# FFN stage: which waits the final normalise step takes before it writes an output home

A Trainium2 kernel in raw Bass, reviewed for correctness before it was run.

## The reference

~~~python
import math
import jax, jax.numpy as jnp
from jax import lax
import numpy as np
D_MODEL = 1024
BATCH = 1
SEQ = 2048
DEPTH = 1
DEC_BATCH = 8
DEC_SEQ = 8
PAST_LEN = 1024
PAGE_SIZE = 128
D_MIX = D_MODEL
H_M = 5
HD_M = 128
D_M = H_M * HD_M
H_A = 6
HD_A = 64
D_A = H_A * HD_A
CONV_W = 4
MLSTM_CHUNK = 64
DILATED_PATTERNS = ((128, 1), (512, 4), (2048, 16))
MAX_WINDOW = 2048
D_FF = ((8 * D_MODEL + 767) // 768) * 256
N_IN = 4 * D_M + 2 * H_M + 3 * D_A
EPS = 1e-6
kernel_name = "hymba_mlstm_dilated_swa_decoder_step"
def rms_norm(x, g):
    xf = x.astype(jnp.float32)
    y = xf * lax.rsqrt(jnp.mean(xf * xf, axis=-1, keepdims=True) + EPS)
    return (y * g.astype(jnp.float32)).astype(x.dtype)
def alibi_slopes():
    return 2.0 ** (-8.0 * jnp.arange(1, H_A + 1, dtype=jnp.float32) / H_A)
def causal_conv(u, buf, w):
    T = u.shape[1]
    cat = jnp.concatenate([buf.astype(u.dtype), u], axis=1)
    out = sum(cat[:, i:i + T] * w[i] for i in range(CONV_W))
    return out, cat[:, T:]
def mlstm_chunkwise(q, k, v, ig, lf, C0, n0, m0):
    B, T, H, D = q.shape
    lc = math.gcd(T, MLSTM_CHUNK)
    nc = T // lc
    f32 = jnp.float32
    def chunks(a):
        a = a.astype(f32)
        return jnp.swapaxes(a.reshape((B, nc, lc) + a.shape[2:]), 0, 1)
    causal = jnp.tril(jnp.ones((lc, lc), dtype=bool))
    def step(carry, inp):
        C, n, m = carry
        qc, kc, vc, ic, fc = inp
        b = jnp.swapaxes(jnp.cumsum(fc, axis=1), 1, 2)
        ih = jnp.swapaxes(ic, 1, 2)
        dlog = jnp.where(causal, b[..., :, None] - b[..., None, :] + ih[..., None, :], -jnp.inf)
        inter = b + m[..., None]
        mt = jnp.maximum(inter, jnp.max(dlog, axis=-1))
        s = jnp.einsum('bthd,bshd->bhts', qc, kc) * jnp.exp(dlog - mt[..., None])
        e_inter = jnp.exp(inter - mt)
        num = jnp.einsum('bhts,bshd->bhtd', s, vc) + e_inter[..., None] * jnp.einsum('bhvk,bthk->bhtv', C, qc)
        den = jnp.sum(s, axis=-1) + e_inter * jnp.einsum('bhk,bthk->bht', n, qc)
        h = num / jnp.maximum(jnp.abs(den), jnp.exp(-mt))[..., None]
        b_last = b[..., -1]
        wlog = b_last[..., None] - b + ih
        m_new = jnp.maximum(b_last + m, jnp.max(wlog, axis=-1))
        w = jnp.exp(wlog - m_new[..., None])
        decay = jnp.exp(b_last + m - m_new)
        C_new = decay[..., None, None] * C + jnp.einsum('bhs,bshv,bshk->bhvk', w, vc, kc)
        n_new = decay[..., None] * n + jnp.einsum('bhs,bshk->bhk', w, kc)
        return (C_new, n_new, m_new), jnp.swapaxes(h, 1, 2)
    init = (C0.astype(f32), n0.astype(f32), m0.astype(f32))
    (C, n, m), hs = lax.scan(step, init, (chunks(q), chunks(k), chunks(v), chunks(ig), chunks(lf)))
    h = jnp.swapaxes(hs, 0, 1).reshape(B, T, H, D)
    return h, C, n, m
def combine_patterns(outs, lses):
    w = jax.nn.softmax(jnp.stack(lses, axis=0), axis=0)
    return jnp.sum(w[..., None] * jnp.stack(outs, axis=0), axis=0)
def dilated_attention_prompt(q, k, v, slopes):
    B, S, H, D = q.shape
    f32 = jnp.float32
    scale = HD_A ** -0.5
    outs, lses = [], []
    for win, dil in DILATED_PATTERNS:
        nw = win // dil
        L = S // dil
        nb = -(-L // nw)
        lp = nb * nw
        def to_blocks(a):
            a = jnp.transpose(a.reshape(B, L, dil, H, D), (0, 2, 1, 3, 4))
            a = jnp.pad(a, ((0, 0), (0, 0), (0, lp - L), (0, 0), (0, 0)))
            return a.reshape(B, dil, nb, nw, H, D)
        qb, kb, vb = to_blocks(q), to_blocks(k), to_blocks(v)
        pad_prev = ((0, 0), (0, 0), (1, 0), (0, 0), (0, 0), (0, 0))
        kc = jnp.concatenate([jnp.pad(kb, pad_prev)[:, :, :-1], kb], axis=3)
        vc = jnp.concatenate([jnp.pad(vb, pad_prev)[:, :, :-1], vb], axis=3)
        qi = jnp.arange(nw)[:, None]
        ki = jnp.arange(2 * nw)[None, :]
        dist = qi + nw - ki
        band = (dist >= 0) & (dist <= nw)
        valid = band[None] & ((jnp.arange(nb)[:, None, None] > 0) | (ki[None] >= nw))
        bias = -slopes[:, None, None] * (dist * dil).astype(f32)[None]
        s = jnp.einsum('brnqhd,brnkhd->brnhqk', qb, kc).astype(f32) * scale + bias
        s = jnp.where(valid[:, None], s, -jnp.inf)
        mx = jnp.max(s, axis=-1, keepdims=True)
        p = jnp.exp(s - mx)
        den = jnp.sum(p, axis=-1)
        o = jnp.einsum('brnhqk,brnkhd->brnqhd', p, vc.astype(f32)) / jnp.moveaxis(den, 3, 4)[..., None]
        lse = jnp.moveaxis(mx[..., 0] + jnp.log(den), 3, 4)
        o = jnp.transpose(o.reshape(B, dil, lp, H, D)[:, :, :L], (0, 2, 1, 3, 4)).reshape(B, S, H, D)
        lse = jnp.transpose(lse.reshape(B, dil, lp, H)[:, :, :L], (0, 2, 1, 3)).reshape(B, S, H)
        outs.append(o)
        lses.append(lse)
    return combine_patterns(outs, lses)
def dilated_attention_sample(q, k_all, v_all, slopes):
    B, T, H, D = q.shape
    f32 = jnp.float32
    scale = HD_A ** -0.5
    wb = k_all.shape[1] - T
    outs, lses = [], []
    for win, dil in DILATED_PATTERNS:
        nw = win // dil
        j = jnp.arange(nw + 1)
        idx = wb + jnp.arange(T)[:, None] - j[None, :] * dil
        valid = idx >= 0
        idx = jnp.maximum(idx, 0)
        kg = k_all[:, idx]
        vg = v_all[:, idx]
        bias = -slopes[:, None, None] * (j * dil).astype(f32)[None, None, :]
        s = jnp.einsum('bthd,btjhd->bhtj', q, kg).astype(f32) * scale + bias
        s = jnp.where(valid, s, -jnp.inf)
        mx = jnp.max(s, axis=-1, keepdims=True)
        p = jnp.exp(s - mx)
        den = jnp.sum(p, axis=-1)
        o = jnp.einsum('bhtj,btjhd->bthd', p, vg.astype(f32)) / jnp.swapaxes(den, 1, 2)[..., None]
        lse = jnp.swapaxes(mx[..., 0] + jnp.log(den), 1, 2)
        outs.append(o)
        lses.append(lse)
    return combine_patterns(outs, lses)
def hybrid_layer(x, params, conv_buf, C0, n0, m0, kv_past):
    (g_mix_pre, g_mix_post, g_ffn_pre, g_ffn_post, w_in, b_gates, w_conv, g_mh,
     w_out, w_gate, w_up, w_down) = params
    B, T, _ = x.shape
    f32 = jnp.float32
    a = rms_norm(x, g_mix_pre)
    z = a @ w_in
    cuts = [2 * D_M, 3 * D_M, 4 * D_M, 4 * D_M + 2 * H_M,
            4 * D_M + 2 * H_M + D_A, 4 * D_M + 2 * H_M + 2 * D_A]
    qk_pre, v_m, o_m, gates, q_a, k_a, v_a = jnp.split(z, cuts, axis=-1)
    qk, new_conv = causal_conv(qk_pre, conv_buf, w_conv)
    qk = jax.nn.silu(qk)
    q_m = qk[..., :D_M].reshape(B, T, H_M, HD_M)
    k_m = qk[..., D_M:].reshape(B, T, H_M, HD_M) * (HD_M ** -0.5)
    gates = gates.astype(f32) + b_gates.astype(f32)
    h_m, C, n, m = mlstm_chunkwise(q_m, k_m, v_m.reshape(B, T, H_M, HD_M),
                                   gates[..., :H_M], jax.nn.log_sigmoid(gates[..., H_M:]),
                                   C0, n0, m0)
    h_m = rms_norm(h_m.astype(x.dtype), g_mh.reshape(H_M, HD_M)).reshape(B, T, D_M)
    h_m = jax.nn.sigmoid(o_m) * h_m
    q_a = q_a.reshape(B, T, H_A, HD_A)
    k_a = k_a.reshape(B, T, H_A, HD_A)
    v_a = v_a.reshape(B, T, H_A, HD_A)
    slopes = alibi_slopes()
    if kv_past is None:
        h_a = dilated_attention_prompt(q_a, k_a, v_a, slopes)
        kv_new = jnp.stack([k_a, v_a], axis=2)[:, T - min(MAX_WINDOW, T):]
    else:
        k_all = jnp.concatenate([kv_past[:, :, 0].astype(k_a.dtype), k_a], axis=1)
        v_all = jnp.concatenate([kv_past[:, :, 1].astype(v_a.dtype), v_a], axis=1)
        h_a = dilated_attention_sample(q_a, k_all, v_all, slopes)
        kv_new = jnp.stack([k_a, v_a], axis=2)
    mix = jnp.concatenate([h_m, h_a.astype(x.dtype).reshape(B, T, D_A)], axis=-1) @ w_out
    x = x + rms_norm(mix, g_mix_post)
    hf = rms_norm(x, g_ffn_pre)
    f = (jax.nn.silu(hf @ w_gate) * (hf @ w_up)) @ w_down
    x = x + rms_norm(f, g_ffn_post)
    return x, kv_new, C, n, m, new_conv
def setup_inputs(seed: int = 0) -> dict:
    key = jax.random.key(seed)
    ks = jax.random.split(key, 24)
    f32 = jnp.float32
    wb = min(MAX_WINDOW, PAST_LEN)
    def nrm(k, shape, s=1.0):
        return s * jax.random.normal(k, shape, f32)
    return {
        "x_prompt": nrm(ks[0], (BATCH, SEQ, D_MODEL)),
        "x_sample": nrm(ks[1], (DEC_BATCH, DEC_SEQ, D_MODEL)),
        "cache_kv": nrm(ks[2], (DEPTH, DEC_BATCH, wb, 2, H_A, HD_A)),
        "state_C": nrm(ks[3], (DEPTH, DEC_BATCH, H_M, HD_M, HD_M), 0.05),
        "state_n": nrm(ks[4], (DEPTH, DEC_BATCH, H_M, HD_M), 0.1),
        "state_m": nrm(ks[5], (DEPTH, DEC_BATCH, H_M), 0.5),
        "state_conv": nrm(ks[6], (DEPTH, DEC_BATCH, CONV_W - 1, 2 * D_M)),
        "g_mix_pre": 1.0 + nrm(ks[7], (DEPTH, D_MODEL), 0.02),
        "g_mix_post": 1.0 + nrm(ks[8], (DEPTH, D_MODEL), 0.02),
        "g_ffn_pre": 1.0 + nrm(ks[9], (DEPTH, D_MODEL), 0.02),
        "g_ffn_post": 1.0 + nrm(ks[10], (DEPTH, D_MODEL), 0.02),
        "w_in": nrm(ks[11], (DEPTH, D_MODEL, N_IN), D_MODEL ** -0.5),
        "b_gates": jnp.concatenate(
            [nrm(ks[12], (DEPTH, H_M), 0.1),
             jnp.linspace(3.0, 6.0, H_M, dtype=f32)[None] + nrm(ks[13], (DEPTH, H_M), 0.1)], axis=-1),
        "w_conv": nrm(ks[14], (DEPTH, CONV_W, 2 * D_M), CONV_W ** -0.5),
        "g_mh": 1.0 + nrm(ks[15], (DEPTH, D_M), 0.02),
        "w_out": nrm(ks[16], (DEPTH, D_MIX, D_MODEL), D_MIX ** -0.5),
        "w_gate": nrm(ks[17], (DEPTH, D_MODEL, D_FF), D_MODEL ** -0.5),
        "w_up": nrm(ks[18], (DEPTH, D_MODEL, D_FF), D_MODEL ** -0.5),
        "w_down": nrm(ks[19], (DEPTH, D_FF, D_MODEL), D_FF ** -0.5),
    }
def reference(x_prompt, x_sample, cache_kv, state_C, state_n, state_m, state_conv,
              g_mix_pre, g_mix_post, g_ffn_pre, g_ffn_post, w_in, b_gates, w_conv, g_mh,
              w_out, w_gate, w_up, w_down):
    f32 = jnp.float32
    B = x_prompt.shape[0]
    hp, hs = x_prompt, x_sample
    kv_p, C_p, n_p, m_p, cv_p = [], [], [], [], []
    kv_s, C_s, n_s, m_s, cv_s = [], [], [], [], []
    for l in range(DEPTH):
        params = (g_mix_pre[l], g_mix_post[l], g_ffn_pre[l], g_ffn_post[l], w_in[l], b_gates[l],
                  w_conv[l], g_mh[l], w_out[l], w_gate[l], w_up[l], w_down[l])
        hp, kv, C, n, m, cv = hybrid_layer(
            hp, params,
            jnp.zeros((B, CONV_W - 1, 2 * D_M), hp.dtype),
            jnp.zeros((B, H_M, HD_M, HD_M), f32),
            jnp.zeros((B, H_M, HD_M), f32),
            jnp.zeros((B, H_M), f32),
            None)
        kv_p.append(kv); C_p.append(C); n_p.append(n); m_p.append(m); cv_p.append(cv)
        hs, kv, C, n, m, cv = hybrid_layer(
            hs, params, state_conv[l], state_C[l], state_n[l], state_m[l], cache_kv[l])
        kv_s.append(kv); C_s.append(C); n_s.append(n); m_s.append(m); cv_s.append(cv)
    return (hp, hs,
            jnp.stack(kv_p), jnp.stack(kv_s),
            jnp.stack(C_p), jnp.stack(n_p), jnp.stack(m_p), jnp.stack(cv_p),
            jnp.stack(C_s), jnp.stack(n_s), jnp.stack(m_s), jnp.stack(cv_s))
_drawn_inputs = setup_inputs
def setup_inputs(seed=0):
    import zlib
    import numpy as np
    out = dict(_drawn_inputs(seed))
    spreads = {}
    factors = {'g_mix_post': 3.604, 'g_ffn_pre': 3.429, 'g_ffn_post': 5.047, 'g_mh': 3.737}
    for name, (base, spread) in spreads.items():
        noise = np.random.default_rng([zlib.crc32(name.encode()), seed]).standard_normal(out[name].shape)
        drawn = base * np.exp(spread * noise) if base else spread * noise
        out[name] = __import__('jax').numpy.asarray(drawn.astype(out[name].dtype))
    for name, factor in factors.items():
        out[name] = (out[name] * factor).astype(out[name].dtype)
    return out
~~~

## The kernel before

This version passed the check below.

Parts that the change does not touch are left out, as marked.

~~~python
from contextlib import ExitStack
import concourse.bass as bass
from concourse import mybir
F32 = mybir.dt.float32
BF16 = mybir.dt.bfloat16
ALU = mybir.AluOpType
ACT = mybir.ActivationFunctionType
ds = bass.ds
P = 128
D_MODEL = 1024
SEQ = 2048
DEC_BATCH = 8
DEC_SEQ = 8
PAST_LEN = 1024
H_M, HD_M = 5, 128
H_A, HD_A = 6, 64
D_M = H_M * HD_M
D_A = H_A * HD_A
CONV_W = 4
HIST = CONV_W - 1
D_FF = ((8 * D_MODEL + 767) // 768) * 256
EPS = 1e-6
NSAMP = DEC_BATCH * DEC_SEQ
NTOK = SEQ + NSAMP
TILES = SEQ // P
SAMPLE_TILE = TILES
KT = D_MODEL // P
CHUNK = 512
CHUNKS = [(c * CHUNK, CHUNK) for c in range(SEQ // CHUNK)] + [(SEQ, NSAMP)]
NC = len(CHUNKS)
COL_Q, COL_K, COL_V, COL_O = 0, D_M, 2 * D_M, 3 * D_M
COL_GATES = 4 * D_M
COL_QA = COL_GATES + 2 * H_M
COL_KA = COL_QA + D_A
PAIRS = H_A // 2
F_GATE_ROW = 32
GATE_ROWS = F_GATE_ROW + H_M
SOFT_ROW = 64
SEGMENTS = TILES + DEC_BATCH
FAR = PAST_LEN - 512
FAR_STRIDE = 16
FAR_TILES = FAR * DEC_SEQ // FAR_STRIDE // P
NEAR_TILES = (PAST_LEN - FAR) // P
CACHE_TILES = FAR_TILES + NEAR_TILES
KEYS = CACHE_TILES * P + DEC_SEQ
HT = H_A * DEC_SEQ
Q_ROWS = 2 * DEC_SEQ
ROW_TILE = 32
Q_TILES = (H_A // 2 - 1) * ROW_TILE + Q_ROWS
OWN_Q = H_A // 2 * DEC_BATCH * Q_ROWS
CONSTANTS = ("ident", "attn_bias", "sample_bias", "causal", "sample_causal", "member", "carries", "own_head")
# ... lines 52 to 61 left out
class Sems:
    def __init__(self, nc):
        self._nc, self._taken = nc, []
    def new(self, *names):
        made = [self._nc.alloc_semaphore(name=n) for n in names]
# ... lines 67 to 87 left out
DILATIONS = (1, 4, 16)
BAND = (2 * P, 2 * P, P)
BAND_AT = (0, 2 * P, 4 * P)
BAND_COLS = 5 * P
ROW = HD_A + 2
VROW = 2 * 2 * (HD_A + 1)
# ... lines 94 to 106 left out
CLASSES = DILATIONS[2]
RUN = (P // CLASSES, P * DILATIONS[1] // CLASSES, P)
# ... lines 109 to 126 left out
def stage_inputs_and_prompt_attention(nc, g, sems):
    X_SLOTS = 4
    N_GATES = 2 * H_M
    GATES_AT = 2 * D_A
# ... lines 131 to 139 left out
    PT, PROBS, STAGES, AHEAD, LOWS, SORTS = 3, 3, 3, 3, 8, 8
    SOFT_AT = (13, 14, 15)
    SOFT_PARTS = (slice(0, 12 * P), slice(12 * P, NTOK))
    stores_before = lambda slot, step: (step - slot + STAGES - 1) // STAGES
    with ExitStack() as ctx:
        sb = lambda n, s, d=F32, to=ctx: to.enter_context(nc.sbuf_tensor(n, s, d))
        pb = lambda n, w=CHUNK, to=ctx: to.enter_context(nc.psum_tensor(n, [P, w], F32))
# ... lines 147 to 193 left out
        bias_in = sems.new("a_bias_in0", "a_bias_in1")
        store = sems.new(*(f"a_store{i}" for i in range(STAGES)))
        (w_hi_done, w_split, zeroed, q_ready, q_hi_done, q_done, rows_ready, rows_act, rows_dve, vh_done, v_done,
         kv_done, k_turned, k_high, k_done, s_ready, s_done, exp_done, p_turned, p_high, p_done, pv_done, o_kept, q_sorted, low_kept) = sems.new(
# ... lines 198 to 223 left out
        with nc.Block() as block:
            @block.sync
            def _(sp):
# ... lines 227 to 275 left out
                for step in range(n_units // 2):
# ... lines 277 to 283 left out
                    src = stage[step % STAGES][:, 0:n, :, :].rearrange("p j a c -> p j (a c)")
                    sp.dma_start(dst, src).then_inc(store[step % STAGES], 16)
                    k = sequence_of(2 * step)
                    if k == len(sequence_end) - 1 and 2 * step == sequence_end[k - 1]:
# ... lines 288 to 296 left out
                for s in range(STAGES):
                    sp.wait_ge(store[s], stores_before(s, n_units // 2) * 16)
            @block.gpsimd
            def _(pool):
# ... lines 301 to 308 left out
                def keep_low(u):
                    pair, pat, a, q_tiles = units[u]
                    step, n = u // 2, len(q_tiles)
                    if u % 2 == 0 and step >= STAGES:
                        pool.wait_ge(store[step % STAGES], step // STAGES * 16)
                    pool.wait_ge(s_done, u + 1)
                    nc.gpsimd.tensor_copy(stage[step % STAGES][:, 0:n, a, HD_A + 1], low[:, u % LOWS, 0:n]).then_inc(low_kept, 1)
# ... lines 316 to 341 left out
            def _(pe):
# ... lines 343 to 471 left out
                for u in range(n_units):
                    if u + AHEAD < n_units:
                        scores(u + AHEAD)
                    if chunk := q_chunk_of(u):
                        pair, i, k = chunk
                        queries(pair, i, range(KT) if k is None else [k])
                    if u + 1 < n_units:
                        turn_probs(u + 1)
                    weigh_values(u)
            @block.scalar
            def _(act):
# ... lines 483 to 552 left out
                def keep_output(u):
# ... lines 554 to 556 left out
                    if u % 2 == 0 and u // 2 >= STAGES:
                        act.wait_ge(store[u // 2 % STAGES], u // 2 // STAGES * 16)
                    nc.scalar.activation(stage[u // 2 % STAGES][:, 0:n, a, 0:HD_A + 1],
                                         ps_o[u % 2][:, 0:n * (HD_A + 1)].rearrange("p (j c) -> p j c", j=n),
# ... lines 561 to 768 left out
TAB_LOG, TAB_SIZE = 0, 4
TAB_DECAY = (TILES + 1) * TAB_SIZE
TAB_CONV = TAB_DECAY + SEGMENTS
TAB_GAIN = TAB_CONV + 2 * CONV_W
TAB_HIST = TAB_GAIN + 1
TAB_N = TAB_HIST + 2 * DEC_BATCH * HIST
TAB = TAB_N + DEC_BATCH
K_SCALE = HD_M ** -0.5
ROW_W, ROW_E, ROW_M = 32, 64, 96
def stage_sample_and_gates(nc, g, sems):
    NEW = CACHE_TILES * P
    BIG = CHUNK // P
    with ExitStack() as ctx:
        sb = lambda n, s, d=F32: ctx.enter_context(nc.sbuf_tensor(n, s, d))
        pb = lambda n, s: ctx.enter_context(nc.psum_tensor(n, s, F32))
# ... lines 784 to 816 left out
        O_FIRST = 5
        O_GROUPS = ((ps_o, 0, O_FIRST), (ps_s[0], O_FIRST, DEC_BATCH))
# ... lines 819 to 832 left out
        TOK_BANKS = [ps_big[0], ps_big[1], ps_small[1], ps_big[0], ps_big[1]]
        groups = [list(range(t, t + 4)) for t in range(0, TILES, 4)] + [[TILES]]
        EARLY_GROUPS = 3
# ... lines 836 to 843 left out
        with nc.Block() as block:
# ... lines 845 to 890 left out
            def _(pe):
# ... lines 892 to 932 left out
                def scores(b, slot):
# ... lines 934 to 939 left out
                    for half, (c0, c1) in enumerate(((0, CHUNK), (CHUNK, KEYS))):
                        for q, k in ((q_hi, k_hi), (q_hi, k_lo), (q_lo, k_hi)):
                            for pair in range(PAIRS):
                                at = (pair * DEC_BATCH + b) * Q_ROWS
                                mm = nc.tensor.matmul(ps_s[half][pair * ROW_TILE:(pair + 1) * ROW_TILE, 0:c1 - c0],
                                                      q[:, at:at + ROW_TILE], k[slot][:, pair, c0:c1], start=q is q_hi and k is k_hi,
                                                      stop=q is q_lo)
                    mm.then_inc(s_ready, 1)
                def turn_rows(b, slot):
# ... lines 949 to 1221 left out
def stage_mlstm(nc, g, sems):
    n_units, n_steps = 2 * NC, TILES
    n_all = TILES + 1
    V_SLOTS = 3
    heads = range(H_M)
    with ExitStack() as ctx:
        sb = lambda n, s, d=F32: ctx.enter_context(nc.sbuf_tensor(n, s, d))
        pb = lambda n, s: ctx.enter_context(nc.psum_tensor(n, s, F32))
# ... lines 1230 to 1298 left out
        SAMPLE_COL = TILES * TAB_SIZE
# ... lines 1300 to 2004 left out
HIDDEN_TILES = D_FF // P
PAIR = 2 * CHUNK
N_PAIRS = SEQ // PAIR
PAIR_TILES = PAIR // P
HK = KT // 2
PART = 2
PARTS = HIDDEN_TILES // PART
UNITS = N_PAIRS * HIDDEN_TILES
PRODUCTS = 7
A11, S1, S2, A12, S3, S4, A22 = range(PRODUCTS)
B11, T1, T2, B21, T3, B22, T4 = range(PRODUCTS)
W_ORDER = [A11, A22, S1, S2, A12, S3, S4]
X_S1, X_S2, X_SD = range(PRODUCTS, PRODUCTS + 3)
SUM_ORDER = [[T1, T3, T2, T4, X_SD], [T1, T3, T2, T4]]
T_ORDER = [[B11, B21, T1, T2, T3, X_S1, X_S2, X_SD, B22, T4], [B11, T1, B21, T2, T3, B22, T4]]
DOWN_ORDER = list(range(PAIR_TILES // 2, PAIR_TILES)) + list(range(PAIR_TILES // 2))
assert SEQ % PAIR == 0 and N_PAIRS == 2 and HIDDEN_TILES % PART == 0
def t_at(q, j):
    return (len(T_ORDER[0]) if q else 0) + T_ORDER[q].index(j) + 1
def sum_at(q, j):
# ... lines 2025 to 2028 left out
def stage_mix_out(nc, g, sems):
    HALVES = D_MODEL // CHUNK
    PAT = len(DILATIONS)
    AHEAD = 2
    STEPS = 9
    with ExitStack() as ctx:
        sb = lambda n, s, d=F32: ctx.enter_context(nc.sbuf_tensor(n, s, d))
# ... lines 2036 to 2049 left out
        ps_y = [g.mix_y[0], ctx.enter_context(nc.psum_tensor("o_ps_y1", [P, D_MODEL], F32))]
        turned = [ctx.enter_context(nc.psum_tensor(f"o_turned{i}", [P, KT, P], F32)) for i in range(2)]
# ... lines 2052 to 2059 left out
        comb_in = [g.o_comb_in0, comb_in1]
        x_in, store = [x_in0, x_in1], [store0, store1]
        def mixed(mix_m, mix_a, mix_s, k, t, s, n):
            if k < H_M:
# ... lines 2064 to 2071 left out
        SPLIT_IN_STEP = {4: B11, 5: B21, 9: T1, 12: T2, 15: T3}
        SUM_IN_STEP = {8: T1, 10: T3, 11: T2, 13: T4}
        with nc.Block() as block:
            @block.sync
            def _(sp):
# ... lines 2077 to 2086 left out
                def move(t, s, n, more):
# ... lines 2088 to 2090 left out
                    wait_before(sp, (gain_in, 32), x1_done, t + 1)
                    sp.dma_start(token_rows(g.y_prompt, g.y_sample, t, n), x1[s][0:n, :]).then_inc(store[s], 16)
                    if more == P:
                        sp.dma_start(x[s][:, :], g.x_prompt[ds((t + 2) * P, P), :]).then_inc(x_in[s], 16)
# ... lines 2095 to 2101 left out
                move(TILES, 0, NSAMP, 0)
                sp.wait_ge(store[0], (TILES // 2 + 1) * 16)
                sp.wait_ge(store[1], TILES // 2 * 16)
            @block.tensor
            def _(pe):
# ... lines 2107 to 2161 left out
            def _(act):
# ... lines 2163 to 2183 left out
                def step(t, s, n, nth, first, more):
                    act.wait_ge(y_ready, t + 1)
                    if t < 2:
                        for sem in g.last_stores[t]:
                            act.wait_ge(sem, H_M * 16)
                    act.wait_ge(store[s], nth * 16)
                    nc.scalar.activation(x1[s][0:n, :], ps_y[s][0:n, :], ACT.Square,
                                         accum_out=ss_y[s][0:n, :]).then_inc(ss_y_done, 1)
# ... lines 2192 to 2218 left out
            def _(dve):
# ... lines 2220 to 2271 left out
                def sum_tokens(j):
                    x11, x12 = quarter(g.x32, 0, False, False), quarter(g.x32, 0, False, True)
                    x21, x22 = quarter(g.x32, 0, True, False), quarter(g.x32, 0, True, True)
                    if j == T1:
                        dve.wait_ge(turned_free, PAIR_TILES + 2)
                        dve.wait_ge(g.t_low, t_at(0, B11))
                        into, one, other = x11, x12, x11
                    elif j == T3:
                        dve.wait_ge(g.t_sums, sum_at(0, T1))
                        into, one, other = x12, x22, x12
                    elif j == T2:
                        dve.wait_ge(g.t_low, t_at(0, T1))
                        into, one, other = x11, x22, x11
                    else:
                        dve.wait_ge(g.t_sums, sum_at(0, T2))
                        dve.wait_ge(g.t_low, t_at(0, B21))
                        into, one, other = x21, x21, x11
                    nc.vector.tensor_tensor(into, one, other, ALU.subtract).then_inc(g.t_sums, 1)
                def split_tokens(j):
                    dve.wait_ge(g.t_high, t_at(0, j))
                    nc.vector.tensor_tensor(g.t_lo[j], t_from[j], g.t_hi[j], ALU.subtract).then_inc(g.t_low, 1)
                def step(t, s, n, nth, first, more):
                    dve.wait_ge(rstd_y_done, t + 1)
# ... lines 2295 to 2313 left out
def stage_ffn(nc, g, sems):
    HALVES = D_MODEL // CHUNK
    NEAR, AWAY, SAMPLE = range(3)
# ... lines 2317 to 2325 left out
    SAMPLE_TURNED = PARTS * n_down[0]
    N_FINAL = TILES + 1
    with ExitStack() as ctx:
        sb = lambda n, s, d=F32: ctx.enter_context(nc.sbuf_tensor(n, s, d))
        two = lambda n, s, d=F32: [sb(f"{n}{i}", s, d) for i in range(2)]
        raw_gate, raw_up, raw_down = g.m_w_raw0, g.m_w_raw1, sb("f_raw_down", [P, D_MODEL])
        w_sum_area = sb("f_w_sums", [P, 4 * HK * P])
        w_sum = {j: w_sum_area[:, i * HK * P:(i + 1) * HK * P].rearrange("p (k c) -> p k c", k=HK) for i, j in enumerate((S1, S2, S3, S4))}
        w_hi = [[sb(f"f_w_hi{j}", [P, HK, P], BF16)] * 2 if j != A22 else two(f"f_w_hi{j}_", [P, HK, P], BF16)
                for j in range(PRODUCTS)]
        w_lo = [[sb(f"f_w_lo{j}", [P, HK, P], BF16)] * 2 if j != A22 else two(f"f_w_lo{j}_", [P, HK, P], BF16)
                for j in range(PRODUCTS)]
        after_table = g.table[:, :, :].rearrange("p h c -> p (h c)")
        s_cell = HK * NSAMP
        s_diff = after_table[:, 0:s_cell].rearrange("p (k n) -> p k n", k=HK)
        s_cells = after_table[:, s_cell:3 * s_cell].bitcast(BF16).rearrange("p (i k n) -> p i k n", i=4, k=HK)
        t_hi, t_lo = [{**homes, **{j: sb(f"f_t_{n}{j}", [P, HK, CHUNK], BF16)[:, :, :] for j in (B22, T4)},
                       X_S2: s_cells[:, i, :, :], X_SD: s_cells[:, 2 + i, :, :]}
                      for i, (n, homes) in enumerate((("hi", g.t_hi), ("lo", g.t_lo)))]
        y_area = sb("f_sums_then_y", [P, 2 * D_MODEL])
        t_sum = y_area[:, :].rearrange("p (k c) -> p k c", k=HK)
        whole = lambda tile: tile[:, :, :].rearrange("p k c -> p (k c)")
        y_homes = [y_area[:, i * D_MODEL:(i + 1) * D_MODEL] for i in range(2)]
        last_homes = [y_homes[1], y_homes[0], whole(raw_up), whole(raw_gate), w_sum_area[:, 0:D_MODEL], w_sum_area[:, D_MODEL:],
                      y_homes[1], y_homes[0]]
        y_home = lambda f: y_homes[f % 2] if f <= PAIR_TILES else last_homes[f - PAIR_TILES - 1]
        near, mid, away = two("f_near", [P, CHUNK]), two("f_mid", [P, CHUNK]), two("f_away", [P, CHUNK])
        squares = mid[0][:, :].bitcast(BF16)
        s_gate = g.k_new[:, 0:NSAMP]
        h_hi, h_lo = [(sb(f"f_h_{n}", [P, PART * PAIR], BF16)[:, :], g.k_new[:, (1 + i) * NSAMP:(2 + i) * NSAMP].bitcast(BF16))
                      for i, n in enumerate(("hi", "lo"))]
        down_hi, down_lo = [area[:, HK * NTOK:HK * NTOK + PART * D_MODEL].rearrange("p (i c) -> p i c", i=PART)
                            for area in (g.mix_m_hi, g.mix_m_lo)]
        y_s = sb("f_y_s", [NSAMP, D_MODEL])
        gain = sb("f_gain", [P, D_MODEL])
        power = sb("f_power", [P, 1])
        ss, ms, rstd = two("f_ss", [P, 1]), two("f_ms", [P, 1]), two("f_rstd", [P, 1])
        pb = lambda n, w: ctx.enter_context(nc.psum_tensor(n, [P, w], F32))
        bank1, bank2, bank3 = [pb(f"f_bank1_{i}", CHUNK) for i in range(2)], pb("f_bank2", CHUNK), pb("f_bank3", CHUNK)
        ps_y = [pb(f"f_ps_y{i}", D_MODEL) for i in range(2)]
        s_gate_ps, s_up_ps = ps_y[1][:, 0:NSAMP], ps_y[1][:, CHUNK:CHUNK + NSAMP]
        (down_in, gain_in, store0, store1, p_done, y_ready, w_high, down_high, kept, silu_done,
         h_high, ss_done, w_sums, w_low, down_low, combined, hidden_done, h_done, total_done, y_done,
         rstd_step) = sems.new(
            "f_down_in", "f_gain_in", "f_store0", "f_store1", "f_p_done", "f_y_ready",
            "f_w_high", "f_down_high", "f_kept", "f_silu_done", "f_h_high", "f_ss_done", "f_w_sums", "f_w_low",
            "f_down_low", "f_combined", "f_hidden_done", "f_h_done", "f_total_done", "f_y_done", "f_rstd_step")
        gate_in, up_in, store = g.f_gate_in, g.f_up_in, [store0, store1]
        t_high, t_low, t_sums = g.t_high, g.t_low, g.t_sums
        upper, lower = slice(0, HK), slice(HK, KT)
        gate1, gate2, up1, up2 = raw_gate[:, upper, :], raw_gate[:, lower, :], raw_up[:, upper, :], raw_up[:, lower, :]
        w_from = {A11: gate1, A12: gate2, A22: up2, **w_sum}
        s_cols = slice(SEQ, NTOK)
        def t_from(q, j):
            x11, x12 = quarter(g.x32, q, False, False), quarter(g.x32, q, False, True)
            x21, x22 = quarter(g.x32, q, True, False), quarter(g.x32, q, True, True)
            return {B11: x11, T2: x11, B21: x21, T4: x21, B22: x22, T3: x12, T1: t_sum, X_S1: g.x32[:, upper, s_cols],
                    X_S2: g.x32[:, lower, s_cols], X_SD: s_diff}[j]
        def h_all(h, i, rows):
            if rows == SAMPLE:
                return h[1][:, i * NSAMP:(i + 1) * NSAMP]
            first = i * PAIR + (CHUNK if rows == AWAY else 0)
            return h[0][:, first:first + CHUNK]
        def h_at(h, i, rows, n=0):
            return h_all(h, i, rows) if rows == SAMPLE else h_all(h, i, rows)[:, n * P:(n + 1) * P]
        def down_rows(n):
            return SAMPLE if n == PAIR_TILES else AWAY if DOWN_ORDER[n] >= PAIR_TILES // 2 else NEAR
        in_k = lambda tile: tile.rearrange("p (k c) -> p k c", k=KT)
        def total(q, n):
            if n == PAIR_TILES:
                return g.x32[:, :, s_cols]
            at = q * PAIR + DOWN_ORDER[n] * P
            return g.x32[:, :, at:at + P]
        def final_tile(f):
            if f == PAIR_TILES:
                return in_k(y_s[:, :]), NSAMP, SAMPLE_TILE
            t = f if f < PAIR_TILES else PAIR_TILES + DOWN_ORDER[f - PAIR_TILES - 1]
            return g.x32[:, :, t * P:(t + 1) * P], P, t
        def totalled(f):
            if f == PAIR_TILES:
                return SAMPLE_TURNED + 1
            return down_at(1, PARTS - 1) + f - PAIR_TILES if f > PAIR_TILES else down_at(0, PARTS - 1) + 1 + DOWN_ORDER.index(f)
        with nc.Block() as block:
            @block.sync
            def _(sp):
                def load_up(u):
                    m = u % HIDDEN_TILES
                    if u:
                        sp.wait_ge(w_low, w_at(u - 1, A22))
                    sp.dma_start(raw_up[:, :, :], g.w_up[:, m * P:(m + 1) * P].rearrange("(k p) c -> p k c", p=P)).then_inc(up_in, 16)
                def load_gate(u):
                    m = u % HIDDEN_TILES
                    sp.wait_ge(w_low, w_at(u - 1, A12))
                    sp.dma_start(raw_gate[:, :, :], g.w_gate[:, m * P:(m + 1) * P].rearrange("(k p) c -> p k c", p=P)).then_inc(gate_in, 16)
                sp.dma_start(gain[:, :], g.g_ffn_post.to_broadcast([P, D_MODEL])).then_inc(gain_in, 16)
                for u in range(UNITS):
                    if u + 1 < UNITS:
                        load_up(u + 1)
                        load_gate(u + 1)
                sp.wait_ge(store[0], (N_FINAL + 1) // 2 * 16)
                sp.wait_ge(store[1], N_FINAL // 2 * 16)
            @block.tensor
            def _(pe):
                def multiply(u, j, bank, first):
                    q = pair_of(u)
                    pe.wait_ge(w_low, w_at(u, j))
                    if u % HIDDEN_TILES == 0:
                        pe.wait_ge(t_low, t_at(q, j))
                    for k in range(HK):
                        high, low = w_hi[j][u % 2][:, k, :], w_lo[j][u % 2][:, k, :]
                        nc.tensor.matmul(bank[:, :], high, t_hi[j][:, k, :], start=first and k == 0, stop=False, skip_group_check=True)
                        nc.tensor.matmul(bank[:, :], high, t_lo[j][:, k, :], start=False, stop=False, skip_group_check=True)
                        mm = nc.tensor.matmul(bank[:, :], low, t_hi[j][:, k, :], start=False, stop=k == HK - 1, skip_group_check=True)
                    return mm
                def multiply_sample(u, j, x, bank, first, last):
                    for k in range(HK):
                        mm = product(nc.tensor, bank, w_hi[j][u % 2][:, k, :], w_lo[j][u % 2][:, k, :], t_hi[x][:, k, :],
                                     t_lo[x][:, k, :], first and k == 0, last and k == HK - 1)
                    return mm
                def sample(u):
                    pe.wait_ge(w_low, w_at(u, A12))
                    if u == 0:
                        pe.wait_ge(t_low, t_at(0, X_SD))
                    elif u % PART:
                        pe.wait_ge(hidden_done, row_at(u - 1, SAMPLE))
                    else:
                        pe.wait_ge(total_done, down_at(0, u // PART))
                    multiply_sample(u, A11, X_S1, s_gate_ps, True, False)
                    multiply_sample(u, A12, X_S2, s_gate_ps, False, True)
                    multiply_sample(u, S1, X_S1, s_up_ps, True, False)
                    return multiply_sample(u, A22, X_SD, s_up_ps, False, True)
                def first_product(u):
                    if u >= 2:
                        pe.wait_ge(hidden_done, row_at(u - 2, NEAR))
                    mm = multiply(u, A11, bank1[u % 2], True)
                    if pair_of(u) == 0:
                        mm = sample(u)
                    mm.then_inc(p_done, 1)
                def second_product(u):
                    if u:
                        pe.wait_ge(combined, 3 * u)
                    multiply(u, S1, bank3, True).then_inc(p_done, 1)
                def unit(u):
                    one = bank1[u % 2]
                    if u != HIDDEN_TILES:
                        first_product(u)
                        second_product(u)
                    pe.wait_ge(kept, 3 * u + 1)
                    multiply(u, S2, one, False).then_inc(p_done, 1)
                    multiply(u, A12, bank2, True).then_inc(p_done, 1)
                    pe.wait_ge(kept, 3 * u + 3)
                    multiply(u, S3, one, False).then_inc(p_done, 1)
                    multiply(u, S4, bank3, False).then_inc(p_done, 1)
                    pe.wait_ge(combined, 3 * u + 2)
# ... lines 2480 to 2534 left out
            def _(act):
# ... lines 2536 to 2567 left out
                def unit(u):
# ... lines 2569 to 2593 left out
                    if u == 0:
                        t_split(0, T4)
                    down_split(u)
                    if sample:
# ... lines 2598 to 2618 left out
                for q in range(N_PAIRS):
                    for part in range(PARTS):
                        for i in range(PART):
                            unit(q * HIDDEN_TILES + part * PART + i)
                        if q == 0 and part == PARTS - 1:
# ... lines 2624 to 2626 left out
                            t_split(1, B22)
                            t_split(1, T4)
                        if q and part <= PAIR_TILES:
                            square(part)
# ... lines 2631 to 2633 left out
            def _(pool):
# ... lines 2635 to 2649 left out
                def add_to_residual(f):
                    _, n, t = final_tile(f)
                    pool.wait_ge(y_done, f + 1)
                    dst = g.y_prompt[t * P:(t + 1) * P, :] if n == P else g.y_sample
                    pool.dma_start(dst, y_home(f)[0:n, :], accum_op=ALU.add).then_inc(store[f % 2], 16)
                load_down(0)
                for u in range(UNITS):
# ... lines 2657 to 2669 left out
            def _(dve):
# ... lines 2671 to 2690 left out
                def t_split(q, j):
                    dve.wait_ge(t_high, t_at(q, j))
                    nc.vector.tensor_tensor(t_lo[j], t_from(q, j), t_hi[j], ALU.subtract).then_inc(t_low, 1)
                def sample_difference():
                    nc.vector.tensor_tensor(s_diff, g.x32[:, lower, s_cols], g.x32[:, upper, s_cols],
                                            ALU.subtract).then_inc(t_sums, 1)
                def t_sum_up(j):
# ... lines 2698 to 2704 left out
                    elif j == T2:
                        dve.wait_ge(t_sums, sum_at(1, T3))
                        dve.wait_ge(t_low, t_at(1, B11))
                        one, other, how = x12, x11, ALU.add
                    else:
                        dve.wait_ge(t_sums, sum_at(1, T2))
                        dve.wait_ge(t_low, t_at(1, B21))
                        one, other, how = x21, x11, ALU.subtract
                    nc.vector.tensor_tensor(t_from(1, j), one, other, how).then_inc(t_sums, 1)
# ... lines 2714 to 2718 left out
                    high, low = [h_all(h, u % PART, rows) for h in (h_hi, h_lo)]
                    nc.vector.tensor_tensor(low, hidden, high, ALU.subtract).then_inc(h_done, 1)
                def sample_hidden(u):
                    dve.wait_ge(silu_done, silu_at(u, SAMPLE))
                    nc.vector.tensor_tensor(s_gate, s_gate, s_up_ps, ALU.mult).then_inc(hidden_done, 1)
                def combine_near(u):
                    v = u % 2
                    dve.wait_ge(kept, 3 * u + 1)
                    dve.wait_ge(p_done, made(u, A12))
                    nc.vector.tensor_tensor(near[v][:, :], bank2[:, :], near[v][:, :], ALU.add).then_inc(combined, 1)
                def combine_mid(u):
                    v = u % 2
                    dve.wait_ge(kept, 3 * u + 2)
                    dve.wait_ge(p_done, made(u, S3))
                    nc.vector.tensor_tensor(mid[v][:, :], bank1[v][:, :], mid[v][:, :], ALU.add).then_inc(combined, 1)
                def combine_away(u):
                    v = u % 2
                    dve.wait_ge(kept, 3 * u + 3)
                    dve.wait_ge(p_done, made(u, S4))
                    nc.vector.tensor_tensor(away[v][:, :], bank3[:, :], away[v][:, :], ALU.add).then_inc(combined, 1)
                def hide_away(u):
                    v = u % 2
                    dve.wait_ge(silu_done, silu_at(u, AWAY))
                    nc.vector.tensor_tensor(away[v][:, :], mid[v][:, :], away[v][:, :], ALU.mult).then_inc(hidden_done, 1)
                    keep_low(u, AWAY, away[v][:, :])
                def hide_near(u):
                    v = u % 2
                    dve.wait_ge(silu_done, silu_at(u, NEAR))
                    dve.wait_ge(p_done, made(u, A22))
                    nc.vector.tensor_tensor(near[v][:, :], bank1[v][:, :], near[v][:, :], ALU.mult).then_inc(hidden_done, 1)
                    keep_low(u, NEAR, near[v][:, :])
                def unit(u):
                    more, sample = u + 1 < UNITS, pair_of(u) == 0
                    if more:
                        w_sum_up(u + 1)
                        w_split(u + 1, A11)
                        w_split(u + 1, A22)
                        w_split(u + 1, S1)
                        if u == HIDDEN_TILES - 1:
                            t_split(1, B11)
                        w_split(u + 1, S2)
                    down_split(u)
                    if sample:
                        sample_hidden(u)
                    combine_near(u)
                    if sample:
                        keep_low(u, SAMPLE, s_gate)
                    if u == HIDDEN_TILES - 1:
                        t_split(1, T1)
                    if more:
                        w_split(u + 1, A12)
                    combine_mid(u)
                    if more:
                        w_split(u + 1, S3)
                    combine_away(u)
                    if more:
                        w_split(u + 1, S4)
                    hide_away(u)
                    hide_near(u)
                def add_down(q, part, n):
                    at = down_at(q, part) + n
                    tile = total(q, n)
                    fresh = ps_y[n % 2][:, 0:KT * NSAMP if n == PAIR_TILES else D_MODEL].rearrange("p (k c) -> p k c", k=KT)
                    dve.wait_ge(y_ready, at + 1)
                    if part == 0:
                        nc.vector.tensor_copy(tile, fresh).then_inc(total_done, 1)
                    else:
                        nc.vector.tensor_tensor(tile, tile, fresh, ALU.add).then_inc(total_done, 1)
                def keep_sample():
                    dve.wait_ge(y_ready, SAMPLE_TURNED + 1)
                    nc.vector.tensor_copy(y_s[:, :], ps_y[0][0:NSAMP, :]).then_inc(total_done, 1)
                def finish(f):
                    s, (tile, n, _) = f % 2, final_tile(f)
                    if f == 0:
                        dve.wait_ge(gain_in, 16)
                        dve.wait_ge(t_low, t_at(1, T4))
                    if f >= 2:
                        dve.wait_ge(store[s], f // 2 * 16)
                    dve.wait_ge(rstd_step, 3 + 2 * f)
                    nc.vector.scalar_tensor_tensor(in_k(y_home(f))[0:n], tile[0:n], rstd[s][0:n, 0:1], in_k(gain[:, :])[0:n], ALU.mult,
                                                   ALU.mult).then_inc(y_done, 1)
                def first_unit():
                    sum_weights(0, S1)
                    w_split(0, A11)
                    sum_weights(0, S2)
                    sum_weights(0, S3)
                    w_split(0, A22)
                    w_split(0, S1)
                    sum_weights(0, S4)
                    sample_difference()
                    w_split(0, S2)
                    w_split(0, A12)
                    for j in (X_S1, X_S2, X_SD):
                        t_split(0, j)
                    w_split(0, S3)
                    w_split(0, S4)
                    t_split(0, B22)
                    w_sum_up(1)
                    sample_hidden(0)
                    combine_near(0)
                    keep_low(0, SAMPLE, s_gate)
                    t_split(0, T4)
                    combine_mid(0)
                    w_split(1, A11)
                    w_split(1, A22)
                    combine_away(0)
                    w_split(1, S1)
                    w_split(1, S2)
                    w_split(1, A12)
                    down_split(0)
                    hide_away(0)
                    w_split(1, S3)
                    hide_near(0)
                    w_split(1, S4)
                def turn_over(n):
                    if n == 0:
                        t_sum_up(T2)
                    elif n == 1:
                        t_split(1, B21)
                    elif n == 2:
                        t_sum_up(T4)
                    elif n == 3:
                        t_split(1, T2)
                    elif n == 4:
                        t_split(1, T3)
                    elif n == 5:
                        t_split(1, B22)
                    elif n == 6:
                        t_split(1, T4)
                for q in range(N_PAIRS):
                    for part in range(PARTS):
                        for i in range(PART):
                            u = q * HIDDEN_TILES + part * PART + i
                            if u:
                                unit(u)
                            else:
                                first_unit()
                            if q and part == 0 and i == 0:
                                keep_sample()
                        for n in range(n_down[q]):
                            add_down(q, part, n)
                            if q == 0 and part == PARTS - 1:
                                turn_over(n)
                            if q and part == PARTS - 1 and n:
                                finish(PAIR_TILES + n)
                        if q == 0 and part == PARTS - 2:
                            t_sum_up(T1)
                            t_sum_up(T3)
                        if q and part <= PAIR_TILES:
                            finish(part)
                finish(N_FINAL - 1)
N_IN = 4 * D_M + 2 * H_M + 3 * D_A
def views():
# ... lines 2872 to 2930 left out
def build(nc, dram):
    with ExitStack() as ctx:
        sems = Sems(nc)
        g = Program(dram)
        internal = lambda name, shape, d=F32: nc.dram_tensor(name, shape, d, kind="Internal").ap()
# ... lines 2936 to 2938 left out
        sb = lambda scope, n, s, d=F32: scope.enter_context(nc.sbuf_tensor(n, s, d))
# ... lines 2940 to 2945 left out
        with ExitStack() as kept, ExitStack() as mix:
            g.table = sb(kept, "table", [P, H_M, TAB])
            g.a_vb = g.m_w_raw0[:, :, :].rearrange("p k c -> p (k c)").bitcast(BF16)
            g.m_w_in0 = nc.alloc_semaphore(name="m_w_in0")
# ... lines 2950 to 2976 left out
            g.mix_y = [mix.enter_context(nc.psum_tensor(f"m_ps_then_y{i}", [P, D_MODEL], F32)) for i in range(1)]
# ... lines 2978 to 2988 left out
            g.t_hi, g.t_lo = [{B11: in_bf16[:, i, :, :], X_S1: by_row(area, SEQ, NSAMP),
                               **{j: by_row(area, i_row * CHUNK, CHUNK) for i_row, j in enumerate((B21, T1, T2, T3))}}
                              for i, area in enumerate((g.mix_m_hi, g.mix_m_lo))]
            g.f_up_in, g.t_high, g.t_low, g.t_sums = sems.new("f_up_in", "f_t_high", "f_t_low", "f_t_sums")
            stage_mlstm(nc, g, sems)
            stage_mix_out(nc, g, sems)
            mix.close()
            stage_ffn(nc, g, sems)
def kernel(**inputs):
# ... lines 2998 to 3002 left out
    for name, shape in views().items():
        arrays[f"in_{name}"] = np.ascontiguousarray(inputs[name]).reshape(shape)
        dram[name] = nc.dram_tensor(f"in_{name}", shape, F32, kind="ExternalInput").ap()
    for name, table in shape_constants().items():
        arrays[f"const_{name}"] = np.ascontiguousarray(table, dtype=np.float32)
        dram[name] = nc.dram_tensor(f"const_{name}", table.shape, F32, kind="ExternalInput").ap()
    for name, shape in output_shapes().items():
        dram[name] = nc.dram_tensor(f"out_{name}", shape, F32, kind="ExternalOutput").ap()
# ... lines 3011 to 3014 left out
~~~

## The change

The final step writes each normalised tile into a home buffer, and the Pool queue adds it to the residual in DRAM. Some late tiles use homes that have never held an output: the raw weight buffers and the weight-sum area. The change makes `finish` wait only for the store that last used the same home, computed by `stores_for_home`, and lets fresh homes go ahead at once. It also drops the first tile's wait on the token splits, which earlier waits already cover.

~~~diff
--- before.py
+++ after.py
@@ -2400,8 +2400,12 @@
             if f == PAIR_TILES:
                 return in_k(y_s[:, :]), NSAMP, SAMPLE_TILE
             t = f if f < PAIR_TILES else PAIR_TILES + DOWN_ORDER[f - PAIR_TILES - 1]
             return g.x32[:, :, t * P:(t + 1) * P], P, t
+        def stores_for_home(f):
+            home = y_home(f)
+            same = [e for e in range(f) if y_home(e) is home]
+            return same[-1] // 2 + 1 if same else 0
         def totalled(f):
             if f == PAIR_TILES:
                 return SAMPLE_TURNED + 1
             return down_at(1, PARTS - 1) + f - PAIR_TILES if f > PAIR_TILES else down_at(0, PARTS - 1) + 1 + DOWN_ORDER.index(f)
@@ -2790,11 +2794,10 @@
                 def finish(f):
                     s, (tile, n, _) = f % 2, final_tile(f)
                     if f == 0:
                         dve.wait_ge(gain_in, 16)
-                        dve.wait_ge(t_low, t_at(1, T4))
-                    if f >= 2:
-                        dve.wait_ge(store[s], f // 2 * 16)
+                    if stored := stores_for_home(f):
+                        dve.wait_ge(store[s], stored * 16)
                     dve.wait_ge(rstd_step, 3 + 2 * f)
                     nc.vector.scalar_tensor_tensor(in_k(y_home(f))[0:n], tile[0:n], rstd[s][0:n, 0:1], in_k(gain[:, :])[0:n], ALU.mult,
                                                    ALU.mult).then_inc(y_done, 1)
                 def first_unit():
~~~

## The check

The check is the build for the chip, then a run in the instruction-level simulator with its race detector on. The run must end, and the outputs must be finite and agree with the reference within bounds. The ways it can end:

A. it passes
B. a data race: two accesses to the same memory (SBUF, PSUM or DRAM) that nothing orders, a PSUM bank conflict among them
C. a semaphore race: a wait that different increments can meet, or an increment or clear that is not ordered with a wait and can change what the wait sees
D. deadlock or hang: instructions wait on each other for ever, whether the build finds the cycle, the simulator stops, or the run times out
E. NaN or inf turns up in an output or on the way
F. wrong values: finite, but they differ from the reference by more than the check allows
G. a read of memory that was never written or still holds another tile's data, or an access out of bounds
H. the build refuses the kernel: no space, an operand or instruction that the hardware rules do not allow, or a check of the builder such as low-precision accumulation
I. the chip stops the program with an error

## The review, before the run

**Homes and indices.** PAIR_TILES is 8, N_FINAL is 17 and PARTS is 11.
- Tiles 0–8 alternate `y_homes[0]` and `y_homes[1]`. Tiles 9 and 10 use `y_homes[1]` and `y_homes[0]`.
- Tiles 11–14 use `raw_up`, `raw_gate` and the two halves of `w_sum_area`. Tiles 15 and 16 use `y_homes[1]` and `y_homes[0]`.
- All homes are objects held in lists built once, so `y_home(e) is home` is a sound test.
- Each repeated home keeps its parity, so `store[s]` is the semaphore of the earlier user.

**The dropped `t_low` wait.** `y_area` doubles as `t_sum`, which is read by ACT and by DVE in `t_split(1, T1)`.
- `t_sum_up(T4)` on DVE waits for `t_at(1, B21)` = 13, which is past `t_at(1, T1)` = 12. That split itself waited for `t_high`.
- For unit 22 PE waits on `t_low` for every product, T4 included. DVE's `hide_near(22)` then waits `made(u, A22)` before `finish(0)`. This is safe.

**Fresh homes.** The last reads of the raw weights and sums feed the `w_high` and `w_low` chains. PE waits on `w_low`, and DVE waits on `y_ready` in `add_down` before `finish(11)`. The removed store waits were not what protected these buffers. Safe as far as the shown lines go.

**Values waited for.** Tiles 2–10 get the same numbers as before: tile 8 waits 64, tile 9 waits 64, tile 10 waits 80. Tiles 11–14 wait for nothing. Tile 15 waits `store[1] >= 80` and tile 16 waits `store[0] >= 96`. Counted in issue order, store 9 is the fifth on `store[1]` and store 10 the sixth on `store[0]`, so the arithmetic is right. No wait exceeds its supply, the final SP waits of 144 and 128 are met, and the change only removes or lowers waits of a version that passed, so there is no deadlock.

**Least trusted place: stores in flight on one semaphore.** Pool issues `pool.dma_start(dst, y_home(f)[0:n, :], accum_op=ALU.add).then_inc(store[f % 2], 16)` after only `pool.wait_ge(y_done, f + 1)`.
- The old wait `f // 2 * 16` did a second job. It kept `finish(f)`, and so the issue of store f, behind completion of store f−2. Each store semaphore therefore had at most one DMA outstanding.
- Now `finish(11)` and `finish(13)` take no store wait, so stores 9, 11 and 13 can all be outstanding on `store[1]`.
- With stores 1, 3, 5 and 7 complete, the count is 64. `finish(15)` needs 16 more, and these can come partly from store 11 or 13 while store 9 is still reading `y_homes[1]`.
- The Trainium skill's DMA page says a DMA posts its sixteen increments from engines that finish independently. It adds that two DMAs in flight on one semaphore can satisfy an intermediate wait early, and that sharing a queue gives no completion order.
- `store[0] >= 96` at tile 16 has the same fault, with stores 10, 12 and 14.
- No shown line gives another order. SP waits on the stores only at the very end, and the visible Pool code never waits on them.

Likely timing would hide this. Each tile of the last part costs a dozen matmuls, so store 9 would probably finish before store 11 starts, and values would come out right. A detector that works from ordering should still object to the wait. The overwrite of `y_homes[1]` against store 9's read is the data race that follows, but the ambiguous wait comes before it.

**Numerics and layout.** Arithmetic, shapes, gains and destination rows are unchanged. The rows are disjoint for every f.

Chances: A 24%, B 8%, C 62%, D 1%, E 0.5%, F 2%, G 1%, H 1%, I 0.5%.

Forecast: C

## The result

The version failed with a semaphore race.

~~~text
SemaphoreRace: DVE (I-36950) waits for semaphore $235 f_store1 >= 80, which can be met by Pool (I-34516) (incremented it to 80) and also by Pool (I-34544) (incremented it to 112): on hardware the wait may pass after either.
~~~

## The repair

A later version passed the same check. Against the failing version:

~~~diff
--- before.py
+++ after.py
@@ -2341,19 +2341,19 @@
         s_cells = after_table[:, s_cell:3 * s_cell].bitcast(BF16).rearrange("p (i k n) -> p i k n", i=4, k=HK)
         t_hi, t_lo = [{**homes, **{j: sb(f"f_t_{n}{j}", [P, HK, CHUNK], BF16)[:, :, :] for j in (B22, T4)},
                        X_S2: s_cells[:, i, :, :], X_SD: s_cells[:, 2 + i, :, :]}
                       for i, (n, homes) in enumerate((("hi", g.t_hi), ("lo", g.t_lo)))]
         y_area = sb("f_sums_then_y", [P, 2 * D_MODEL])
         t_sum = y_area[:, :].rearrange("p (k c) -> p k c", k=HK)
         whole = lambda tile: tile[:, :, :].rearrange("p k c -> p (k c)")
         y_homes = [y_area[:, i * D_MODEL:(i + 1) * D_MODEL] for i in range(2)]
         last_homes = [y_homes[1], y_homes[0], whole(raw_up), whole(raw_gate), w_sum_area[:, 0:D_MODEL], w_sum_area[:, D_MODEL:],
-                      y_homes[1], y_homes[0]]
+                      raw_down[:, :], g.u_area[:, 0:D_MODEL]]
         y_home = lambda f: y_homes[f % 2] if f <= PAIR_TILES else last_homes[f - PAIR_TILES - 1]
         near, mid, away = two("f_near", [P, CHUNK]), two("f_mid", [P, CHUNK]), two("f_away", [P, CHUNK])
         squares = mid[0][:, :].bitcast(BF16)
         s_gate = g.k_new[:, 0:NSAMP]
         h_hi, h_lo = [(sb(f"f_h_{n}", [P, PART * PAIR], BF16)[:, :], g.k_new[:, (1 + i) * NSAMP:(2 + i) * NSAMP].bitcast(BF16))
                       for i, n in enumerate(("hi", "lo"))]
         down_hi, down_lo = [area[:, HK * NTOK:HK * NTOK + PART * D_MODEL].rearrange("p (i c) -> p i c", i=PART)
                             for area in (g.mix_m_hi, g.mix_m_lo)]
         y_s = sb("f_y_s", [NSAMP, D_MODEL])
@@ -2395,22 +2395,18 @@
             if n == PAIR_TILES:
                 return g.x32[:, :, s_cols]
             at = q * PAIR + DOWN_ORDER[n] * P
             return g.x32[:, :, at:at + P]
         def final_tile(f):
             if f == PAIR_TILES:
                 return in_k(y_s[:, :]), NSAMP, SAMPLE_TILE
             t = f if f < PAIR_TILES else PAIR_TILES + DOWN_ORDER[f - PAIR_TILES - 1]
             return g.x32[:, :, t * P:(t + 1) * P], P, t
-        def stores_for_home(f):
-            home = y_home(f)
-            same = [e for e in range(f) if y_home(e) is home]
-            return same[-1] // 2 + 1 if same else 0
         def totalled(f):
             if f == PAIR_TILES:
                 return SAMPLE_TURNED + 1
             return down_at(1, PARTS - 1) + f - PAIR_TILES if f > PAIR_TILES else down_at(0, PARTS - 1) + 1 + DOWN_ORDER.index(f)
         with nc.Block() as block:
             @block.sync
             def _(sp):
                 def load_up(u):
                     m = u % HIDDEN_TILES
@@ -2789,20 +2785,22 @@
                     else:
                         nc.vector.tensor_tensor(tile, tile, fresh, ALU.add).then_inc(total_done, 1)
                 def keep_sample():
                     dve.wait_ge(y_ready, SAMPLE_TURNED + 1)
                     nc.vector.tensor_copy(y_s[:, :], ps_y[0][0:NSAMP, :]).then_inc(total_done, 1)
                 def finish(f):
                     s, (tile, n, _) = f % 2, final_tile(f)
                     if f == 0:
                         dve.wait_ge(gain_in, 16)
-                    if stored := stores_for_home(f):
-                        dve.wait_ge(store[s], stored * 16)
+                    if 2 <= f <= PAIR_TILES + 2:
+                        dve.wait_ge(store[s], f // 2 * 16)
+                    if f == N_FINAL - 1:
+                        dve.wait_ge(p_done, made(UNITS - 1, A11))
                     dve.wait_ge(rstd_step, 3 + 2 * f)
                     nc.vector.scalar_tensor_tensor(in_k(y_home(f))[0:n], tile[0:n], rstd[s][0:n, 0:1], in_k(gain[:, :])[0:n], ALU.mult,
                                                    ALU.mult).then_inc(y_done, 1)
                 def first_unit():
                     sum_weights(0, S1)
                     w_split(0, A11)
                     sum_weights(0, S2)
                     sum_weights(0, S3)
                     w_split(0, A22)
~~~

## Which parts matter

Each of these was run through the same check:

- only the part of the repair at lines 2350 to 2350 (from `y_homes[1], y_homes[0]]`) of the failing version: passed the check
- only the part of the repair at lines 2798 to 2799 (from `if stored := stores_for_home(f):`) of the failing version: failed with a data race ("RaceCondition: Single-core race (core 0) / WRITE(f_sums_then_y) without proper synchronization with prior op READ(f_sums_then_y) that updates f_store1 to 80, but this WRITE only waited on f_store1 >= 64. The prior op is SDMA packets on SWDGE queue 0 (qPoolDynamic) engines 0,1,2,3,4,5,6,7,8,9,10,11,12,13,14,15 (#89 on engine 0). / Prior Instruction I-34516 :  PL DMACopy wait:S[f_y_done]>=10 out=[dt.float32@out_y_prompt_set+1572864:[[1024, 128], [1, 1024]]] in=[dt.float32@f_sums_then_y_set+1024:[[2048, 128], [1, 1024]]] queue=qPoolDynamic mode=Copy oob_is_")

## Why

**What changed.** Before, `finish(f)` waited `dve.wait_ge(store[s], f // 2 * 16)` for every f from 2 on. Store f is issued only after `pool.wait_ge(y_done, f + 1)`, so that wait also held it back until store f−2 had completed. Each store semaphore therefore had at most one DMA in flight.

The new line `if stored := stores_for_home(f):` keeps a wait only where a home repeats. Tiles 11 to 14 use fresh homes, so they wait for no store. Tiles 15 and 16 return to `y_homes[1]` and `y_homes[0]`.

**The message, counted out.** Odd tiles add 16 each to `f_store1` through `.then_inc(store[f % 2], 16)`.
- Stores 1, 3, 5 and 7 make 64. Store 9 makes 80, store 11 makes 96 and store 13 makes 112.
- The only `finish` that waits for 80 on `store[1]` is `finish(15)`. Its home was last used by tile 9, and 9 // 2 + 1 = 5.
- I-34516 "incremented it to 80", so it is store 9. The race text of the partial run agrees: I-34516 waits `S[f_y_done]>=10`, reads `f_sums_then_y` at offset 1024 and writes from element 1572864, which is row 1536, the start of token tile 12; `final_tile(9)` gives that tile.
- I-34544 "incremented it to 112", so it is store 13.

No shown wait on the path to `finish(15)` or to the issue of stores 11 and 13 orders store 9's completion before them. Increments of a later store can then bring the count to 80 while store 9 still reads `y_homes[1]`. The wait does not identify the DMA it was written for.

**What cures it.** The home line does so alone: `raw_down[:, :], g.u_area[:, 0:D_MODEL]]` in place of `y_homes[1], y_homes[0]]`, and that run passed. Tiles 15 and 16 then repeat no home, so `stores_for_home` returns 0 and the ambiguous waits disappear together with the reuse they guarded. This is a cure: nothing overwrites a home whose store may be in flight. The remaining store waits, for tiles 2 to 10, each have at most one store outstanding on their semaphore. The final SP waits, 144 and 128, ask for the full totals.

**What does not cure it.** The new conditions in `finish`, run alone, drop the store waits at 15 and 16 but keep the old homes. The check then reported a data race: a write to `f_sums_then_y` that "only waited on f_store1 >= 64" against store 9's read. So no other wait orders that write after store 9's read.

**What is beside the fault.**
- `if 2 <= f <= PAIR_TILES + 2:` with `f // 2 * 16` gives the same numbers as `stores_for_home` for tiles 2 to 10. Removing the helper is tidying.
- `dve.wait_ge(p_done, made(UNITS - 1, A11))` applies to tile 16, whose new home is in `g.u_area`; the other uses of that area are not shown. The home-only run passed without it.
- The dropped `dve.wait_ge(t_low, t_at(1, T4))` stays dropped in the passing versions, so it played no part.

**Not settled.** The output does not say why the tool names store 13 and not store 11. It also does not show whether `store[0] >= 96` at tile 16 would be reported by itself; by the same count it has the same weakness. Putting back `f // 2 * 16` for every f from 2 on, with the `t_low` wait still gone, should also pass (not run).

## On a chip

By the skill and the code, it can do harm: the Trainium skill's "DMA: Bandwidth & Descriptors" says two in-flight DMAs sharing a semaphore can satisfy a wait before the earlier one has landed, as was seen on trn2. Here `finish(15)` could overwrite `y_homes[1]` while store 9 still reads it, and token tile 12 (output rows 1536 to 1663) could get wrong values added. How likely that is was not measured; the matmuls of the last part may give store 9 time to finish.

## The review in hindsight

The review forecast C and named the semaphore, the value, the waiting tile and the stores involved. The deciding step was to ask what else the removed wait had done: "It kept `finish(f)`, and so the issue of store f, behind completion of store f−2." From that it concluded that stores 9, 11 and 13 could be outstanding together and that 80 could be reached without store 9. The tool named stores 9 and 13.

It also did not stop at "the arithmetic is right". The counts do match in issue order, and a check of counts alone would have passed this change. Its remark that a data race on `y_homes[1]` lies behind the ambiguous wait fits the partial run that dropped the wait but kept the old homes, where nothing else ordered the two accesses.

Its finding that the dropped `t_low` wait is safe agrees with the passing versions, which leave it out. Its claim about `store[0] >= 96` was not tested separately. The runs show no real flaw.

## What to carry to other kernels

When a wait is removed because a buffer is fresh, check whether the wait also limited how many DMAs were in flight on its semaphore. A threshold below the total identifies one DMA only if no later DMA on that semaphore can be in flight before that one has completed. If several may be in flight, consider a semaphore for each reused buffer, or distinct buffers whose stores are waited for at the full total; either way, check that each buffer's earlier readers are ordered before its next write. Here, dropping the ambiguous wait while keeping the reuse gave a data race, as the partial run shows.
